# A change to a kernel

A Trainium2 kernel in Tile. Each change is traced through the code before it is run; then its result is given, and at the end why.

## The inputs

From the reference program:

~~~python
D_MODEL = 1024
BATCH = 1
SEQ = 512
DEPTH = 1
D_MIX = D_MODEL
D_GROUP = D_MIX // 4
HEAD_DIM = 64
N_HEADS = D_GROUP // HEAD_DIM
Q_BLOCK = 128
RWKV_LORA = 32
CONV_WIDTH = 4
LRU_C = 8.0
RMS_EPS = 1e-6
GN_EPS = 64e-5
N_RWKV_SHIFT = 3 * D_GROUP + 2 * RWKV_LORA
N_IN = 14 * D_GROUP + N_HEADS + 2 * RWKV_LORA
DEPTH_2 = 2
GRID_W = 64
CTX_LEN = 256
N_MIXERS = 4
GROUP_W = D_MODEL // N_MIXERS
MIX_W = N_MIXERS * GROUP_W
N_FOURIER = GROUP_W // HEAD_DIM
N_DIFF = GROUP_W // HEAD_DIM
DIFF_QK = HEAD_DIM // 2
DIFF_V = HEAD_DIM
N_NA = GROUP_W // HEAD_DIM
NA_KH_MAX = 8
NA_KW = 16
N_GMLP = GROUP_W // HEAD_DIM
CHUNK = 128
D_FF = 2816
CONV_W = 3
ROPE_BASE = 10000.0
EPS = 1e-6
IN_W = GROUP_W + 3 * GROUP_W + 3 * GROUP_W + 2 * GROUP_W
_drawn_inputs = setup_inputs
def setup_inputs(seed=0):
    out = dict(first_inputs(seed))
    for name, value in second_inputs(seed + 1).items():
        if name != "x":
            out[name + "_2"] = value
    return out
def setup_inputs(seed=0):
    import zlib
    import numpy as np
    out = dict(_drawn_inputs(seed))
    spreads = {}
    factors = {'rwkv_w2': 8.0,
     'rwkv_a0': 4.527,
     'rwkv_a2': 4.866,
     'rwkv_k_k': 4.205,
     'rwkv_k_a': 3.335,
     'rwkv_ln_g': 4.309,
     'rwkv_ln_b': 8.0,
     'lru_b_a': 8.0,
     'lru_b_x': 8.0,
     'g_mix_2': 8.0,
     'g_ffn_2': 6.663,
     'diff_qn_2': 8.0,
     'diff_kn_2': 8.0,
     'diff_lam_2': 8.0,
     'diff_subln_2': 64.0,
     'na_qn_2': 8.0,
     'na_kn_2': 8.0,
     'na_rpb_2': 64.0,
     'gmlp_norm_2': 8.0,
     'gmlp_b_2': 8.0,
     'ffn_conv_b_2': 7.089}
    for name, (base, spread) in spreads.items():
        noise = np.random.default_rng([zlib.crc32(name.encode()), seed]).standard_normal(out[name].shape)
        drawn = base * np.exp(spread * noise) if base else spread * noise
        out[name] = jnp.asarray(drawn.astype(out[name].dtype))
    for name, factor in factors.items():
        out[name] = (out[name] * factor).astype(out[name].dtype)
    return out
~~~

## The kernel

This version passes the check below. Parts that the changes do not touch are left out, as marked.

~~~python
import math
from contextlib import ExitStack, contextmanager
import numpy as np
import concourse.bass as bass
import concourse.tile as tile
from concourse import mybir
F32 = mybir.dt.float32
F32R = mybir.dt.float32r
BF16 = mybir.dt.bfloat16
AF = mybir.ActivationFunctionType
ALU = mybir.AluOpType
AX = mybir.AxisListType
P = 128
D = 1024
KT = 8
N = 512
NC_ = 256
G = 256
H = 4
DFF = 2816
NFF = 22
FF_CHUNKS = ((0, 6), (6, 6), (12, 5), (17, 5))
NEG = -1e30
KW0 = math.exp(-0.5)
RMS_EPS = 1e-6
GN_EPS = 64e-5
WIN0 = (0, 8, 24, 32)
OUT2 = (((2, 6, 7, 0, 1), (4, 5, 3)),) * 2
OUT_LATE = False
CON_STEPS = {4: "l", 7: "a", 9: "n"}
OUT1 = ((2, 3, 6, 7), (4, 5, 0, 1))
W_BUFS = dict(wr=3, wh=2, wl=2)
N_BUFS = 5
NORM_POOL = (6,)
FINAL_POOL = (1, 4, 6)
# ... lines 36 to 42 stand in the diff
SEQ_N = SEQ_E = SEQ_G = True
POOL_SPLIT = (("e1", "gm"), ())
M_BANKS = dict(dz=4, da="dz", nz=1, nf="nz", dt=1, nt="dt", ft="dt")
C1 = dict(norm_g=8, mu=7, w0=2, a0=2, k_k=2, k_a=2, r_k=2, ln_g=2, ln_b=2,
          conv0=2, conv1=2, conv2=2, conv3=2, conv_b=2, b_a=2, b_x=2, lam=2,
          final_g=8, b_forget=1)
C2 = dict(b_ada=48, g_mix=8, g_ffn=8, fc0=44, fc1=44, fc2=44, fcb=44, subln=1, nqn=1, nkn=1, gn=2)
R2 = dict(dqn=32, dkn=32, dlam=128)
def _offsets(spec):
    off, o = {}, 0
    for k, n in spec.items():
        off[k] = (o, n)
        o += n
    return off, o
C1_OFF, C1_N = _offsets(C1)
C2_OFF, C2_N = _offsets(C2)
R2_OFF, R2_N = _offsets(R2)
class Stream:
# ... lines 61 to 64 left out
class Kern:
    def __init__(self, ctx, tc, a, out, taps=None):
# ... lines 67 to 71 left out
        self.xp = pool("xp")
# ... lines 73 to 81 left out
    def nm(self, s="t"):
        self.uid += 1
        return f"{s}{self.uid}"
    @contextmanager
    def phase(self, name, banks, lanes):
        with self.tc.tile_pool(name="ps_" + name, bufs=1, space=bass.MemoryType.PSUM, reuse_waits="tile") as psp, \
                self.tc.tile_pool(name="wk_" + name, bufs=1, reuse_waits="tile") as work:
            self.psp, self.work, self.banks, self.lanes = psp, work, banks, lanes
            yield
    def ps(self, shape, tag):
        if tag == "ff":
            self.uid += 1
            tag = "mm" if self.uid % 4 == 0 else tag
        if isinstance(self.banks.get(tag), str):
            tag = self.banks[tag]
        if tag == "mm":
            return self.psm.tile(shape, F32, name=self.nm("ps"), tag="mm", bufs=2)
        return self.psp.tile(shape, F32, name=self.nm("ps"), tag=tag, bufs=self.banks[tag])
    def t2(self, n=512):
        if self.lane == "n":
            t = self.np.tile([P, 512], F32, name=self.nm("t2"), tag="t2", bufs=N_BUFS)
        else:
            t = self.work.tile([P, 512], F32, name=self.nm("t2"), tag="t2" + self.lane, bufs=self.lanes[self.lane])
        return t if n == 512 else t[:, :n]
    def small(self, shape, dt=F32, tag=None, bufs=8):
        return self.sm.tile(shape, dt, name=self.nm("sm"), tag=tag or "sm" + self.lane, bufs=bufs)
    def dma(self, out, in_):
        if out.dtype == F32R:
            out = out.bitcast(F32)
        if in_.dtype == F32R:
            in_ = in_.bitcast(F32)
        self.nc.sync.dma_start(out, in_)
# ... lines 114 to 116 left out
    def copy(self, out, in_):
        self.nc.any.tensor_copy(out, in_)
    def split(self, hi, lo, src, eng=None):
        self.nc.scalar.copy(hi, src)
        (eng or self.nc.vector).tensor_tensor(lo, src, hi.bitcast(F32), ALU.subtract)
    def weights(self, dram, nk):
        w, parts = nk * P, []
        for q in range(2):
            raw, hi, lo = (self.wtile(t, F32 if t == "wr" else F32R)[:, :w] for t in ("wr", "wh", "wl"))
            self.dma(raw, dram[:, q * w : (q + 1) * w])
            self.split(hi, lo, raw, self.weng)
            parts.append((hi, lo))
        return parts
    def wtile(self, tag, dt=F32):
        return self.wp.tile([P, 1024], dt, name=self.nm(tag), tag=tag, bufs=W_BUFS[tag])
    def proj_a(self, dram, rhs, evac, nk=KT, tag="mm", order=None):
        nc = self.nc
        parts = self.weights(dram, nk)
        for j in range(2):
            hi, lo = parts[j]
            acc = [self.ps([P, n], tag) for _, _, n in rhs]
            for q, k in enumerate(order or range(nk)):
                wh, wl = hi[:, k * P : (k + 1) * P], lo[:, k * P : (k + 1) * P]
                for s, (fh, fl, _) in enumerate(rhs):
                    nc.tensor.matmul(acc[s], wh, fh(k), start=(q == 0), stop=False)
                    nc.tensor.matmul(acc[s], wh, fl(k), start=False, stop=False)
                if not self.late:
                    for s, (fh, fl, _) in enumerate(rhs):
                        nc.tensor.matmul(acc[s], wl, fh(k), start=False, stop=(q == nk - 1))
            if self.late:
                for q, k in enumerate(order or range(nk)):
                    for s, (fh, fl, _) in enumerate(rhs):
                        nc.tensor.matmul(acc[s], lo[:, k * P : (k + 1) * P], fh(k), start=False, stop=(q == nk - 1))
            for s in range(len(rhs)):
                evac(j, s, acc[s])
    def proj_b(self, dram, groups, tag="mm", at=None, seq=False):
        nc = self.nc
        parts = self.weights(dram, KT)
        def step(bank, lhs, b, i, k, start, stop):
            fh, fl = lhs[2 * b + i]
            hi, lo = parts[k // 4]
            wh, wl = (t[:, (k % 4) * 256 : (k % 4 + 1) * 256] for t in (hi, lo))
# ... lines 159 to 161 left out
        if seq:
            for lhs, evac in groups:
                for b in range(len(lhs) // 2):
                    bank = self.ps([P, 2, 256], tag)
                    for i in range(2):
                        for k in range(KT):
                            step(bank, lhs, b, i, k, k == 0, k == KT - 1)
# ... lines 169 to 171 left out
        for lhs, evac, *t in groups:
            for b in range(len(lhs) // 2):
                banks.append((self.ps([P, 2, 256], t[0] if t else tag), lhs, b, evac))
        order = [(k,) for k in range(KT)] if at is not None else (range(4), range(4, KT))
        for ks in order:
            if at is not None and ks[0] in at:
                at[ks[0]]()
            for bank, lhs, b, evac in banks:
                for i in range(2):
                    for k in ks:
                        step(bank, lhs, b, i, k, k == 0 and i == 0, k == KT - 1 and i == 1)
                if at is None and ks[-1] == KT - 1:
                    evac(b, bank)
        if at is not None:
            for bank, lhs, b, evac in banks:
# ... lines 187 to 205 left out
    def consts(self):
        nc, cp, a = self.nc, self.cp, self.a
        self.c1 = self._ld(cp, "cols1", [P, C1_N])
        cc = cp.tile([P, KT, 2], F32, name="ccv")
        self.dma(cc, a["cc"])
# ... lines 211 to 220 left out
        sg = self.small([P, KT, 2], tag="sg", bufs=1)
        nc.scalar.activation(sg, cc, AF.Sigmoid)
        self.sc = cp.tile([P, KT, 32], F32, name="sc")
        nc.gpsimd.memset(self.sc, 0.0)
        nc.vector.tensor_tensor(self.sc[:, :, 0:2], cc, sg, ALU.mult)
        nc.scalar.activation(s1, s1, AF.Ln)
        nc.vector.tensor_scalar(s2, lam, -1.0, 0.0, ALU.mult, ALU.max)
        nc.vector.tensor_tensor(s2, s1, s2, ALU.subtract)
        nc.vector.tensor_scalar_mul(self.lam8, s2, 8.0)
    def consts2(self):
        nc, cp = self.nc, self.cp
        ld = lambda key, shape, src=None: self._ld(cp, key, shape, src)
        self.ident = ld("ident", [P, P])
        self.hsum = ld("hsum", [P, P])
        self.caus = cp.tile([P, 2, P], BF16, name="caus")
        self.identb = cp.tile([P, P], BF16, name="identb")
        nc.vector.tensor_copy(self.identb, self.ident)
        self.identr = cp.tile([P, P], F32R, name="identr")
        nc.vector.tensor_copy(self.identr, self.ident)
        self.cs64 = self._ld(cp, "cs64", [P, 256])
    def _ld(self, pool, key, shape, src=None, name=None):
        t = pool.tile(shape, F32, name=name or key)
        self.dma(t, self.a[key] if src is None else src)
# ... lines 244 to 247 left out
    def add_sq(self, s, k, key="ss", scale=1.0, first=None):
        sq = self.t2(s.n)
        self.nc.scalar.activation(sq, s.x[:, k, :], AF.Square, scale=scale)
        if (k == 0) if first is None else first:
# ... lines 252 to 263 left out
    def spread(self, s, r):
        tp = self.ps([P, s.n], self.ntag)
        for t in range(s.nt):
            self.nc.tensor.matmul(tp[:, t * P : (t + 1) * P], r[:, t : t + 1].to_broadcast([P, P]), self.ident,
                                  start=True, stop=True)
        out = self.t2(s.n)
        self.copy(out, tp)
# ... lines 271 to 278 left out
    def scale2(self, eng, out, x, col, r):
        if eng is self.nc.gpsimd:
# ... lines 281 to 284 left out
    def norm_split(self, s, gcol, hH, hL, mcol=None):
        nc = self.nc
        for k in range(KT):
            t = self.t2(s.n)
            self.scale2(nc.gpsimd if k in NORM_POOL else nc.vector, t, s.x[:, k, :], gcol(k), s.r)
            if mcol is None:
                self.split(hH[:, k, :], hL[:, k, :], t)
            else:
                nc.scalar.activation(hH[:, k, :], t, AF.Identity, bias=mcol(k))
                nc.vector.scalar_tensor_tensor(hL[:, k, :], t, mcol(k), hH[:, k, :].bitcast(F32),
                                               ALU.add, ALU.subtract)
    def xy(self, s):
        pool = self.xp if s.n == N else self.cxp
        return pool.tile([P, KT, s.n], F32, name=self.nm("xy"), tag="xy" + s.name, bufs=1)
    def load_x(self, s):
        s.x = self.xy(s)
        for k in range(0, KT, 2):
            self.dma(s.x[:, k : k + 2], s.xd[:, k : k + 2])
        for k in range(KT):
            self.add_sq(s, k)
    def store_x(self, s):
        s.xd = self.dp.tile([P, KT, s.n], F32, name=self.nm("xd"), tag="xd" + s.name, bufs=2)
        for k in range(0, KT, 2):
            self.dma(s.xd[:, k : k + 2], s.x[:, k : k + 2])
    def res(self, s, d):
        t = self.t2(s.n)
        self.dma(t, s.xd[:, d])
        return t
    def h_tiles(self, n, s="x"):
        pool = self.hp if n == N else self.cxp
        hH = pool.tile([P, KT, n], F32R, name=self.nm("hH"), tag="hH" + s, bufs=1)
        hL = pool.tile([P, KT, n], F32R, name=self.nm("hL"), tag="hL" + s, bufs=1)
        return hH, hL
    def transpose(self, out, in_):
        k = in_.partition_size() if hasattr(in_, "partition_size") else in_.shape[0]
        self.nc.tensor.transpose(out, in_, self.ident[:k, :k])
    def first_block(self, s, con, filler):
        nc, a = self.nc, self.a
        with self.phase("b1", dict(rw=3, at=2, ad=1), B_LANES):
# ... lines 324 to 327 left out
            self.dma(tmp, a["caus"])
# ... lines 329 to 335 left out
            steps = dict(rw=self.rwkv, ad=filler, fq=lambda: v.update(f=self.qkv(0, 1, 2, 0)), fo=lambda: self.fox(v["f"]),
                         sq=lambda: v.update(s=self.qkv(4, 5, 6, 2)), st=lambda: self.stick(v["s"]), lr=self.lru,
# ... lines 338 to 347 left out
        side = dict(l=lambda: self.load_x(con), a=lambda: self.rstd_a(con), n=con_norm)
# ... lines 349 to 361 left out
        for _ in self.out_split(s, a["wout1"], *OUT1, first, second, hook):
            pass
        self.tap("x1", s.x)
    def final_a(self, s):
# ... lines 366 to 368 left out
        for e, sums in enumerate((s.ss, s.sg)):
# ... lines 370 to 381 left out
    def final_norm(self, s):
        s.r1 = self.spread(s, s.r1)
        for k in range(KT):
# ... lines 385 to 388 left out
        for row, c in which:
# ... lines 390 to 395 left out
    def qkv(self, cq, ck, cv, row):
        nc, a = self.nc, self.a
        self.lane = "qkv"
        kt, v = ([self.t2() for _ in range(2)] for _ in range(2))
# ... lines 400 to 402 left out
        self.proj_a(a["win1"][ck], [self.hx], lambda j, s, acc: self.copy(kt[j], acc))
        self.proj_b(a["win1"][cv], [(self.lhs_x, lambda b, bank: self.copy(
# ... lines 405 to 407 left out
    def flip(self, p, nk, tag):
# ... lines 409 to 412 left out
        self.copy(pt[:, : nk * P], tp[:, : nk * P])
        return pt
    def pv_pair(self, pts, vals, g, out, grid=None, tag="at"):
        acc = self.ps([P, P], tag)
        for kt, v in enumerate(vals):
# ... lines 418 to 421 left out
        self.copy(out, acc if grid is None else grid(acc))
    def fox(self, qkv):
        nc = self.nc
        qp, kt, v = qkv
        self.lane = "at"
        for qt in range(4):
            nk = (qt + 1) * P
            pts = []
            for h in range(H):
                z = self.ps([P, 512], "at")
                nc.tensor.matmul(z[:, :nk], qp(h)[:, qt * P : (qt + 1) * P], kt(h)[:, :nk],
                                 start=True, stop=False)
                nc.tensor.matmul(z[:, :nk], self.sel[:, h : h + 1].to_broadcast([P, P]), self.cumr[:, :nk],
# ... lines 435 to 442 left out
                pts.append(self.flip(p, qt + 1, "at"))
# ... lines 444 to 446 left out
    def stick(self, qkv):
        nc = self.nc
        qp, kt, v = qkv
        self.lane = "at"
        for qt in range(4):
            nk = (qt + 1) * P
            pts = []
            for h in range(H):
                z = self.ps([P, 512], "at")
# ... lines 456 to 462 left out
                nc.vector.tensor_tensor_scan(keep[:, ::-1], keep[:, ::-1],
                                             self.zero.to_broadcast([P, nk]), 1.0, ALU.mult, ALU.add)
                nc.vector.tensor_tensor(beta[:, : nk - 1], beta[:, : nk - 1], keep[:, 1:nk], ALU.mult)
                pts.append(self.flip(beta, qt + 1, "at"))
# ... lines 467 to 469 left out
    def rwkv(self):
        nc, a = self.nc, self.a
        work = self.work
        self.lane = "rw"
        stmp = self.small([P, 4])
        self.dma(stmp, a["sel"])
        self.sel = self.small([P, 4], F32R, tag="sel", bufs=1)
        nc.vector.tensor_copy(self.sel, stmp)
        masks = work.tile([P, 704], BF16, name="masks")
        for i in (0, 352):
            t = self.t2(352)
            self.dma(t, a["masks"][:, i : i + 352])
            nc.vector.tensor_copy(masks[:, i : i + 352], t)
        gmask = masks[:, 0:256].rearrange("p (a t) -> p a t", a=2)
        lmask = masks[:, 256:704].rearrange("p (a t) -> p a t", a=7)
        lora = self.t2()
        self.dma(lora, a["lora"])
# ... lines 487 to 496 left out
        def ev_low(j, s, acc):
# ... lines 498 to 500 left out
            else:
# ... lines 502 to 511 left out
                self.cumr = self.work.tile([P, 512], F32R, name="cumr")
                nc.gpsimd.memset(self.cumr.bitcast(F32), 0.0)
                nc.scalar.activation(self.cumr[0:4, :], s1, AF.Copy, scale=-1.0)
                lo = self.t2()[0:4, :]
                nc.vector.scalar_tensor_tensor(self.cumr[32:36, :], s1, -1.0, self.cumr[0:4, :].bitcast(F32),
                                               ALU.mult, ALU.subtract)
# ... lines 518 to 523 left out
        pairs = [dict(hp=hp, r=fs["r", hp], k=fs["k", hp], v=fs["v", hp]) for hp in range(2)]
        for d in pairs:
            self.rwkv_operands(d, low["t"], lora)
        for d in pairs:
            self.rwkv_gram(d, gmask)
        self.rwkv_inverse(pairs, lmask)
        for d in pairs:
            self.rwkv_free(d)
        for b in range(4):
            for d in pairs:
                self.rwkv_block(d, b)
        for d in pairs:
            self.rwkv_finish(d)
    def rwkv_operands(self, d, low, lora):
# ... lines 538 to 540 left out
        t4 = lambda t: t.rearrange("p (b t) -> p b t", b=4)
# ... lines 542 to 545 left out
        ss = self.ps([P, N], "rw")
        nc.tensor.matmul(ss, self.hsum, sq, start=True, stop=True)
# ... lines 548 to 551 left out
        zw = self.ps([P, N], "rw")
# ... lines 553 to 555 left out
        za = self.ps([P, N], "rw")
# ... lines 557 to 560 left out
        on = self.ones
        for b in range(4):
            s = slice(b * P, (b + 1) * P)
            nc.vector.tensor_tensor_scan(cs[:, s], on, sg[:, s], 0.0, ALU.mult, ALU.add)
        mid = self.small([P, 4], tag="mid", bufs=2)
        fac = self.small([P, 4], tag="fac", bufs=2)
        nc.vector.tensor_copy(mid, t4(cs)[:, :, 63])
        nc.vector.tensor_tensor(fac, t4(cs)[:, :, 127], mid, ALU.subtract)
        nc.vector.tensor_tensor(fac[:, 0:3], fac[:, 0:3], mid[:, 1:4], ALU.add)
        nc.scalar.activation(fac, fac, AF.Exp, scale=-KW0)
        nc.vector.tensor_tensor(t4(cs), t4(cs), mid.rearrange("p (b o) -> p b o", o=1).to_broadcast([P, 4, P]),
                                ALU.subtract)
        nc.vector.tensor_tensor(sg, cs, sg, ALU.subtract)
# ... lines 574 to 586 left out
        bs = self.ps([P, N], "rw")
        nc.tensor.matmul(bs, self.hsum, bon, start=True, stop=True)
        nc.vector.tensor_tensor(bon, bs, v, ALU.mult)
        ar = self.work.tile([P, 4, 2, P], F32, name=self.nm("ar"), tag="ar", bufs=2)
        nc.gpsimd.tensor_tensor(ar[:, :, 0, :], t4(ea), t4(kk), ALU.mult)
        nc.gpsimd.tensor_tensor(ar[:, :, 1, :], t4(er), t4(r), ALU.mult)
        nc.vector.tensor_tensor(kk, kk, ra, ALU.mult)
        be = kk
        nc.vector.tensor_tensor(be, kk, eb, ALU.mult)
        ka = kt_
        nc.vector.tensor_tensor(ka, kt_, eb, ALU.mult)
        tok = {}
        for key, src in (("al", ar[:, :, 0]), ("be", t4(be)), ("ka", t4(ka)), ("v", t4(v))):
            tp = self.ps([P, N], "rw")
            for b in range(4):
                self.transpose(tp[:, b * P : (b + 1) * P], src[:, b])
            t = self.t2()
            self.copy(t, tp)
            tok[key] = t
        d.update(ar=ar, be=be, ka=ka, tok=tok, fac=fac, st=None,
                 tk=lambda key, h, b: tok[key][:, b * P + h * 64 : b * P + h * 64 + 64])
    def rwkv_gram(self, d, gmask):
# ... lines 609 to 621 stand in the diff
                    for i in range(2):
# ... lines 623 to 684 stand in the diff
        up, z, tk = d["up"], d["z"], d["tk"]
# ... lines 686 to 731 stand in the diff
        y8 = yt.rearrange("p (g i) -> p g i", i=64)
        bc = lambda t: t.rearrange("p (g o) -> p g o", o=1).to_broadcast([P, 8, 64])
        mean = self.small([P, 8])
        nc.vector.reduce_sum(mean, y8, AX.X)
        nc.vector.tensor_scalar_mul(mean, mean, 1.0 / 64)
        nc.vector.tensor_tensor(y8, y8, bc(mean), ALU.subtract)
        sq = self.t2()
        nc.scalar.activation(sq, yt, AF.Square)
        var = self.small([P, 8])
        nc.vector.reduce_sum(var, sq.rearrange("p (g i) -> p g i", i=64), AX.X)
        rs = self.rstd_small(var, 1.0 / 64, GN_EPS)
        nc.vector.tensor_tensor(y8, y8, bc(rs), ALU.mult)
        tp = self.ps([P, N], "rw")
        for b in range(4):
            self.transpose(tp[:, b * P : (b + 1) * P], yt[:, b * P : (b + 1) * P])
        yo = self.t2()
        nc.scalar.activation(yo, tp, AF.Identity, bias=col("ln_b"), scale=col("ln_g"))
        y = self.y[:, 4 + hp, :]
        nc.vector.tensor_tensor(y, yo, y, ALU.add)
    def lru(self):
# ... lines 752 to 754 left out
        self.dma(lw, a["lruw"])
# ... lines 756 to 782 left out
            nc.vector.tensor_tensor_scan(self.y[:, 6 + j, :], av, ii, 0.0, ALU.mult, ALU.add)
        self.proj_a(a["win1"][13], [self.hx], ev)
    def col2(self, key, j=0):
        o, n = C2_OFF[key]
        return self.c2[:, o + j : o + j + 1]
    def row2(self, key):
        o, n = R2_OFF[key]
        return self.r2[:, o : o + n]
    def layer_consts(self, li):
        a, cp = self.a, self.lp
        self.c2 = cp.tile([P, C2_N], F32, name=self.nm("c2"), tag="c2", bufs=2)
        self.dma(self.c2, a["cols2"][li])
    def layer_rows(self, li):
        self.r2 = self.lp.tile([P, R2_N], F32, name=self.nm("r2"), tag="r2", bufs=1)
        self.dma(self.r2, self.a["rows2"][li])
    def ada(self, li):
        nc, a = self.nc, self.a
        self.lane = "n"
# ... lines 801 to 815 stand in the diff
            self.transpose(tp, row)
            o = C2_OFF["b_ada"][0] + 4 * g
            nc.vector.tensor_tensor(mod[:, 4 * g : 4 * g + 4, :], tp.rearrange("p (j c) -> p j c", c=32)[:, :, 0:2],
                                    self.c2[:, o : o + 4].rearrange("p (j o) -> p j o", o=1).to_broadcast([P, 4, 2]),
                                    ALU.add)
        return self.c2, mod, self.gain_mod(mod)
    def ada_rows(self, li):
        nc, a = self.nc, self.a
        mod = self.lp.tile([P, 48, 2], F32, name=self.nm("mod"), tag="mod", bufs=2)
        nc.gpsimd.memset(mod, 0.0)
        v = self.work.tile([P, 2, D], F32, name="cr")
        self.dma(v, a["ccr"])
        nc.scalar.activation(v, v, AF.Silu)
        for t in range(48):
            w = self.work.tile([P, D], F32, name=self.nm("wr"), tag="adw", bufs=2)
            self.dma(w, a["wadaT"][t])
            for i in range(2 if t < 16 else 1):
                out = self.work.tile([P, D], F32, name=self.nm("ado"), tag="ado", bufs=1)
                nc.vector.tensor_tensor_reduce(out, w, v[:, i], 1.0, 0.0, ALU.mult, ALU.add, mod[:, t, i : i + 1])
        o, n = C2_OFF["b_ada"]
        nc.vector.tensor_tensor(mod, mod, self.c2[:, o : o + n].rearrange("p (j o) -> p j o", o=1)
                                .to_broadcast([P, n, 2]), ALU.add)
        return self.c2, mod, self.gain_mod(mod)
    def gain_mod(self, mod):
        nc = self.nc
        g = self.lp.tile([P, 2, KT, 2], F32, name=self.nm("gmod"), tag="gmod", bufs=2)
        for q, (key, m) in enumerate((("g_mix", 1), ("g_ffn", 4))):
            o = C2_OFF[key][0]
            nc.vector.scalar_tensor_tensor(
                g[:, q], mod[:, m * 8 : m * 8 + 8, :], 1.0,
                self.c2[:, o : o + 8].rearrange("p (c o) -> p c o", o=1).to_broadcast([P, 8, 2]),
# ... lines 847 to 850 left out
    def modulated(self, s, q, m):
        s.hH, s.hL = self.h_tiles(s.n, s.name)
        g = self.gmod[:, q, :, s.idx]
        if s.r1 is not None:
            g = self.lp.tile([P, KT], F32, name=self.nm("gf"), tag="gf", bufs=1)
# ... lines 856 to 858 left out
    def second_block(self, lat, con):
        nc, tc, a = self.nc, self.tc, self.a
        for li in range(2):
# ... lines 862 to 865 left out
            with self.phase(f"m{li}", M_BANKS, M_LANES):
                self.mp = self.work
# ... lines 868 to 870 left out
                def side(*steps):
                    def run():
                        lane, self.lane, self.ntag = self.lane, "n", "nz"
                        for st in steps:
                            st()
# ... lines 876 to 891 left out
                at = ({K_A: side(na_)}, {K_B: side(nb_)})
                v = {}
                def d0():
                    v["d0"] = self.diff_first(li, d, [lat, con] if last else [con, lat], at, side(bufs))
# ... lines 896 to 907 left out
                def gm():
# ... lines 909 to 922 left out
            with self.phase(f"f{li}", dict(ff=6), {}):
                self.ffn(li, streams)
                self.tap(f"xo_{li}", lat.x)
                if last:
                    for k in range(0, KT, 2):
                        self.dma(self.out[:, k : k + 2], lat.x[:, k : k + 2])
# ... lines 929 to 933 left out
    def joint(self, tag, bufs, dt=F32, w=N + NC_, pool=None):
        return (pool or self.mp).tile([P, w], dt, name=self.nm(tag), tag=tag, bufs=bufs)
    def rhs(self, s):
        return (lambda k: s.hH[:, k, :], lambda k: s.hL[:, k, :], s.n)
    def lhs(self, s):
# ... lines 939 to 977 left out
    def out_split(self, s, dram, ra, rb, first, second, hook=lambda i: None):
# ... lines 979 to 981 left out
        def piece(o, ks):
            w = len(ks) * P
            raw, hi, lo = (self.wtile(t, F32 if t == "wr" else F32R)[:, :w] for t in ("wr", "wh", "wl"))
            self.dma(raw, dram[:, o : o + w])
            self.split(hi, lo, raw, self.weng)
            acc = self.ps([P, s.n], "mm")
            for q, k in enumerate(ks):
                wh, wl = hi[:, q * P : (q + 1) * P], lo[:, q * P : (q + 1) * P]
# ... lines 990 to 993 left out
        runs = [(d, ra, lambda d, acc: first(d, acc, False)) for d in ra] + [(d, rb, second) for d in ra] + \
            [(d, ra + rb, lambda d, acc: first(d, acc, True)) for d in rb]
        o = 0
        for i, (d, ks, ev) in enumerate(runs):
# ... lines 998 to 1005 left out
    def fourier(self, li, streams):
        nc, a = self.nc, self.a
        self.lane = "n"
        self.proj_a(a["win2a"][li, 0], [self.rhs(s) for s in streams],
                    lambda j, q, acc: self.copy(streams[q].y[:, j, :], acc))
        for s in streams:
            m = s.n // 2
            tabs = [self.wtile("wr")[:, : 4 * m] for _ in range(s.nt // 2)]
            for u, t in enumerate(tabs):
                self.dma(t, a["dft" + s.name][u])
            part = lambda tt, o, w: tabs[tt // 2][:, o + tt % 2 * w : o + (tt % 2 + 1) * w]
            for j in range(2):
                pf = [self.t2().rearrange("p (i d) -> p i d", i=2) for _ in range(s.nt // 2)]
                for t in range(s.nt // 2):
# ... lines 1020 to 1023 left out
                    self.copy(pf[t], pp)
                c = self.ps([P, m + 1], "mm")
                sn = self.ps([P, m - 1], "mm")
# ... lines 1027 to 1029 left out
                for tt in range(s.nt):
                    nc.tensor.matmul(sn, pf[tt // 2][:, tt % 2, P:256], part(tt, 2 * m + 2, m - 1),
                                     start=(tt == 0), stop=(tt == s.nt - 1))
                sb = self.t2(m)[:, 1:]
                nc.scalar.copy(sb, sn)
                y = s.y[:, j, :]
                nc.vector.tensor_tensor(y[:, 1:m], c[:, 1:m], sb, ALU.subtract)
                nc.vector.tensor_tensor(y[:, m + 1 : s.n][:, ::-1], c[:, 1:m], sb, ALU.add)
                nc.scalar.copy(y[:, 0 : m + 1 : m], c[:, 0 : m + 1 : m])
    def gmlp(self, li, streams):
        nc, a = self.nc, self.a
        self.lane = "n"
        self.proj_a(a["win2a"][li, 1], [self.rhs(s) for s in streams],
                    lambda j, q, acc: self.copy(streams[q].y[:, 6 + j, :], acc))
        ws = self.mp.tile([P, 512], F32, name=self.nm("gws"), tag="gws", bufs=1)
        self.dma(ws, a["gws"][li])
        bs = self.mp.tile([P, 256], F32, name=self.nm("gbs"), tag="gbs", bufs=1)
        self.dma(bs, a["gbs"][li])
        fs = []
        def evv(s):
            def ev(b, bank):
                f = self.t2()
                self.copy(f.rearrange("p (i d) -> p i d", i=2), bank)
                fs.append((s, b, f))
            return ev
        self.proj_b(a["win2b"][li, 6], [(self.lhs(s), evv(s), *TAG_G[s.idx]) for s in streams], seq=SEQ_G)
        for t in [f for _, _, f in fs[::-1]] + [s.y[:, 6:8, :] for s in streams]:
            nc.scalar.activation(t, t, AF.Gelu_apprx_tanh)
        for s, b, f in fs:
# ... lines 1059 to 1068 left out
            for j in range(2):
                nc.vector.scalar_tensor_tensor(t[:, j], acc[:, j], self.col2("gn", j),
                                               bs[:, j * P : (j + 1) * P].rearrange("p (o q) -> p o q", o=1)
                                               .to_broadcast([P, 2, P]), ALU.mult, ALU.add)
# ... lines 1073 to 1081 left out
    def head_scale(self, out, src, r, nh):
        w = src.shape[1] // nh
        self.nc.vector.tensor_tensor(out.rearrange("p (h d) -> p h d", h=nh), src.rearrange("p (h d) -> p h d", h=nh),
                                     r.rearrange("p (h o) -> p h o", o=1).to_broadcast([P, nh, w]), ALU.mult)
    def diff_setup(self, li, lat, con, ctx_out):
        nc = self.nc
        self.lane = "d"
        dp = self.work
# ... lines 1090 to 1097 left out
        nc.vector.tensor_tensor(lam, es[:, 0:1], es[:, 1:2], ALU.subtract)
# ... lines 1099 to 1103 left out
        sn = dp.tile([P, 4, 2, 32], F32, name=self.nm("rsn"), tag="rsn", bufs=1)
        bc = lambda x, w: x.rearrange("p (o d) -> p o d", o=1).to_broadcast([P, 4, w])
        for q in range(2):
            self.dma(cs[:, :, q], self.a["rope"][:, 0])
            self.dma(sn[:, :, q], self.a["rope"][:, 1])
            nc.vector.tensor_tensor(cs[:, :, q], cs[:, :, q], bc(gains[:, q], 32), ALU.mult)
            for e in range(2):
                half = sn[:, :, q, e * 16 : e * 16 + 16]
# ... lines 1112 to 1118 left out
        return dict(lat=lat, con=con, qs=qs, nlam=nlam, sub=sub, gains=gains, cs=cs, sn=sn, va=va)
    def diff_heads(self, d, s, b, bank, out=None):
        nc = self.nc
        cs, sn, gains = d["cs"], d["sn"], d["gains"]
# ... lines 1123 to 1126 left out
        o = self.t2() if out is None or s is d["lat"] else out
        h4 = lambda x: x.rearrange("p (a h d) -> p a h d", a=4, h=4)
        bc = lambda x, w: x.rearrange("p t a (o d) -> p (t a) o d", o=1).to_broadcast([P, 4, 4, w])
        if s is d["lat"]:
            tt = slice(2 * b, 2 * b + 2)
            nc.gpsimd.tensor_tensor(h4(o), h4(t), bc(cs[:, tt], 32), ALU.mult)
            t2 = self.t2()
            for e in range(2):
                nc.vector.tensor_tensor(h4(t2)[:, :, :, e * 16 : e * 16 + 16],
                                        h4(t)[:, :, :, (1 - e) * 16 : (1 - e) * 16 + 16],
                                        bc(sn[:, tt, :, e * 16 : e * 16 + 16], 16), ALU.mult)
            eih = lambda x, dims: x.rearrange("p (" + dims + " d) -> p e i d", e=2, i=2)
            dst = t if out is None else out
            nc.vector.tensor_tensor(eih(dst, "e i"), eih(o, "i e"), eih(t2, "i e"), ALU.add)
            return dst
        for i in range(2):
            hh = lambda x, dims: x.rearrange("p (" + dims + " h d) -> p i e h d", e=2, i=2, h=4)[:, i]
            nc.gpsimd.tensor_tensor(hh(o, "e i"), hh(t, "i e"), gains.rearrange("p a (o d) -> p a o d", o=1)
                                    .to_broadcast([P, 2, 4, 32]), ALU.mult)
        return o
    def diff_stack(self, d, s, b, o, ks, qst):
        nc = self.nc
        w = slice(s.off + b * 256, s.off + b * 256 + 256)
        for e, (dst, hs) in enumerate(((qst, slice(0, 2)), (ks, slice(0, 3, 2)))):
# ... lines 1151 to 1153 left out
            st = self.work.tile([P, 8, 3, 32], F32R, name=self.nm("hl"), tag="hl", bufs=2)
            nc.scalar.copy(st[:, :, hs], src.to_broadcast([P, 8, 2, 32]))
            nc.vector.tensor_tensor(st[:, :, 2 - e], src[:, :, 0], st[:, :, 0].bitcast(F32), ALU.subtract)
            for m in range(0, 4, 2):
                tp = self.ps([P, 2, 256], "dt")
                for j in range(2):
                    for i in range(2):
                        nc.tensor.matmul(tp[0:96, j, i * P : (i + 1) * P],
                                         st[:, 4 * i + m + j].rearrange("p a d -> p (a d)"), self.identr,
                                         start=True, stop=True)
                self.copy(dst[0:96, m : m + 2, w], tp[0:96])
    def diff_operands(self):
        ks, qst = (self.work.tile([P, 4, N + NC_], F32R, name=self.nm(t), tag=t, bufs=1) for t in ("ks", "qst"))
        self.nc.gpsimd.memset(ks[96:99].bitcast(F32), 1.0)
        return ks, qst
    def diff_first(self, li, d, order, at, bufs):
# ... lines 1170 to 1172 left out
        for q, s in enumerate(order):
            def evqk(b, bank, s=s):
                self.diff_stack(d, s, b, self.diff_heads(d, s, b, bank), ks, qst)
            def evv(b, bank, s=s):
                t = s.off // P + 2 * b
                self.copy(va[:, t : t + 2], bank)
            self.proj_b(a["win2b"][li, 0], [(self.lhs(s), evqk)], at={} if q else at[0])
            if q:
                bufs()
            self.proj_b(a["win2b"][li, 2], [(self.lhs(s), evv)], tag=TAG_V[q], at=None if q else at[1])
# ... lines 1183 to 1232 left out
        nm = sum(s.nt for s in qs)
# ... lines 1234 to 1455 left out
    runs = [(d, ra) for d in ra] + [(d, rb) for d in ra] + [(d, ra + rb) for d in rb]
# ... lines 1457 to 1460 left out
def _win1(w):
    z = lambda n: np.zeros((D, n), w.dtype)
    c = lambda o, n=G: w[:, o : o + n]
    rw = 2052
# ... lines 1465 to 1529 left out
    row = np.concatenate([np.asarray(src[k]).reshape(-1) for k in R2])
# ... lines 1531 to 1545 left out
def _arrays2(i):
# ... lines 1547 to 1560 left out
    up = i["ffn_up_2"].reshape(2, D, 2, NFF, P).transpose(0, 1, 3, 2, 4).reshape(2, D, 2 * DFF)
# ... lines 1562 to 1568 left out
    gb = i["gmlp_b_2"].reshape(2, 2, 2, P)
    a["gbs"] = np.stack([np.repeat(b.transpose(1, 0, 2), 64, axis=0).reshape(P, 256) for b in gb])
    return a
def _const2():
# ... lines 1573 to 1581 left out
    for name, n in (("x", N), ("c", NC_)):
        q = np.arange(n)
        ang = 2.0 * np.pi * (np.outer(q, q) % n) / n
        sc = 1.0 / math.sqrt(64 * n)
# ... lines 1586 to 1627 left out
        block.instructions = ins
# ... lines 1629 to 1657 left out
~~~

## The check

Each version is built for the chip and then run in the instruction-level simulator with its race detector on. The run must end, and the outputs must be finite and agree with the reference within bounds. A version can fail by a data race, a semaphore race, a deadlock, NaN or inf, wrong values, a read of memory that it has not written, or a refusal by the build. The simulator fills memory that was never written with NaN and refuses most reads of bytes that still belong to an earlier tile. Tile gives a tile its slot at its first write; tiles of one tag take their slots in the order in which the code first writes them, while other ready work may be reordered; a deadlock over slots is found when the kernel is built.

## Change 1, to the kernel above

~~~diff
--- before.py
+++ after.py
@@ -36,7 +36,7 @@
 K_A, K_B = 2, 3
 B_ORDER = "rw sq st fq lr g4 g2 g6 ad fo g0"
 M_ORDER = ("d0 e1 a0 n0 na d1 a1 fo gm", "d0 a0 n0 e1 d1 a1 na gm fo")
-B_LANES = dict(rw=29, at=4, qkv=5)
+B_LANES = dict(rw=22, at=4, qkv=5, wa=4)
 M_LANES = dict(d=7, na=4)
 TAG_V = ("dz", "dz")
 TAG_N, TAG_E, TAG_G = ((), ()), ((), ()), ((), ())
@@ -609,13 +609,12 @@
         nc = self.nc
         ar, be, ka, tk = d["ar"], d["be"], d["ka"], d["tk"]
         t4 = lambda t: t.rearrange("p (b t) -> p b t", b=4)
-        d["gb"] = [self.work.tile([P, 4, 2, P], F32, name=self.nm("gb"), tag="gb", bufs=4) for _ in range(2)]
-        d["gk"] = [t4(self.t2()) for _ in range(2)]
-        z = d["z"] = self.t2().rearrange("p (b h i) -> p b h i", b=4, h=2)
+        gb = d["gb"] = self.work.tile([P, 8, 2, P], F32, name=self.nm("gb"), tag="gb", bufs=2)
+        z, yk = (self.t2().rearrange("p (b h i) -> p b h i", b=4, h=2) for _ in range(2))
         gm = gmask.rearrange("p (o a) t -> p o a t", o=1).to_broadcast([P, 2, 2, P])
         for h in range(2):
             c = slice(h * 64, h * 64 + 64)
-            ga = t4(self.t2())
+            ga, gk = t4(self.t2()), t4(self.t2())
             for src in (be, ka):
                 for b in range(0, 4, 2):
                     g = self.ps([P, 2, 2, P], "rw")
@@ -623,62 +622,70 @@
                         nc.tensor.matmul(g[:, i], src[c, (b + i) * P : (b + i + 1) * P], ar[c, b + i],
                                          start=True, stop=True)
                     if src is be:
-                        nc.vector.tensor_tensor(d["gb"][h][:, b : b + 2], g, gm, ALU.mult)
+                        nc.vector.tensor_tensor(gb[:, 4 * h + b : 4 * h + b + 2], g, gm, ALU.mult)
                     else:
-                        for o, m in ((ga, 0), (d["gk"][h], 1)):
+                        for o, m in ((ga, 0), (gk, 1)):
                             nc.vector.tensor_tensor(o[:, b : b + 2], g[:, :, m],
                                                     gmask[:, m : m + 1].to_broadcast([P, 2, P]), ALU.mult)
-            zp = self.ps([P, 4, 64], "rw")
-            for b in range(4):
-                nc.tensor.matmul(zp[:, b], ga[:, b], tk("v", h, b), start=True, stop=True)
-            nc.scalar.copy(z[:, :, h], zp)
+            zp = self.ps([P, 2, 4, 64], "rw")
+            for e, m in enumerate((ga, gk)):
+                for b in range(4):
+                    nc.tensor.matmul(zp[:, e, b], m[:, b], tk("v", h, b), start=True, stop=True)
+            nc.scalar.copy(z[:, :, h], zp[:, 0])
+            nc.scalar.copy(yk[:, :, h], zp[:, 1])
+        kv = self.t2()[:, :192].rearrange("p (b i) -> p b i", b=3)
+        kp = self.ps([P, 3, 64], "rw")
+        for b in range(3):
+            for h in range(2):
+                nc.tensor.matmul(kp[h * 64 : h * 64 + 64, b], tk("ka", h, b), tk("v", h, b), start=True, stop=True)
+        nc.vector.tensor_tensor(kv, kp, d["fac"][:, 0:3].rearrange("p (b o) -> p b o", o=1).to_broadcast([P, 3, 64]),
+                                ALU.mult)
+        d.update(z=z, yk=yk, kv=kv)
     def rwkv_inverse(self, pairs, lmask):
         nc = self.nc
-        halves = (slice(0, 64), slice(64, 128))
-        c4 = lambda x: x.to_broadcast([P, 4, 64])
-        t4 = lambda t: t.rearrange("p (b t) -> p b t", b=4)
-        two = lambda: self.t2().rearrange("p (h b t) -> p h b t", h=2, b=4)
-        idc = c4(lmask[:, 6:7])
+        lo, hi = halves = (slice(0, 64), slice(64, 128))
+        c8 = lambda x: x.to_broadcast([P, 8, 64])
+        t8 = lambda: self.t2().rearrange("p (u t) -> p u t", u=8)
+        idc = c8(lmask[:, 6:7])
         def prod(lhs, rhs):
-            out = self.ps([P, 4, 64], "rw")
-            for b in range(4):
+            out = self.ps([P, 8, 64], "rw")
+            for u in range(8):
                 for q in halves:
-                    nc.tensor.matmul(out[q, b], lhs[q, b], rhs(q, b), start=True, stop=True)
+                    nc.tensor.matmul(out[q, u], lhs[q, u], rhs(q, u), start=True, stop=True)
             return out
-        heads = []
         for d in pairs:
-            cu, cl, gd = two(), two(), two()
-            d["up"] = [t4(self.t2()) for _ in range(2)]
-            for h in range(2):
-                nc.gpsimd.memset(d["up"][h][64:128, :, 0:64], 0.0)
-                for q in halves:
-                    nc.gpsimd.tensor_copy(gd[q, h], d["gb"][h][q, :, 0, q])
-                heads.append((d["gb"][h], d["up"][h], cu[:, h], cl[:, h], gd[:, h]))
+            d["cu"], d["cl"], d["gd"] = t8(), t8(), t8()
+            d["up"] = self.work.tile([P, 8, P], F32, name=self.nm("up"), tag="up", bufs=2)
+            nc.gpsimd.memset(d["up"][64:128, :, 0:64], 0.0)
+            for q in halves:
+                nc.gpsimd.tensor_copy(d["gd"][q], d["gb"][q, :, 0, q])
         for l in range(6):
-            for gb, up, cuh, clh, gd in heads:
-                an, xx = (t[:, i] for t in (two(),) for i in range(2))
-                nc.gpsimd.tensor_tensor(an, gd, c4(lmask[:, l : l + 1]), ALU.mult)
+            for d in pairs:
+                cu, cl = d["cu"], d["cl"]
+                an = t8()
+                nc.gpsimd.tensor_tensor(an, d["gd"], c8(lmask[:, l : l + 1]), ALU.mult)
                 if l == 0:
-                    nc.vector.tensor_tensor(cuh, idc, an, ALU.subtract)
-                    nc.vector.tensor_tensor(clh, idc, prod(an, lambda q, b: self.ident[q, q]), ALU.subtract)
+                    nc.vector.tensor_tensor(cu, idc, an, ALU.subtract)
+                    nc.vector.tensor_tensor(cl, idc, prod(an, lambda q, u: self.ident[q, q]), ALU.subtract)
                     continue
-                self.copy(xx, prod(an, lambda q, b: clh[q, b]))
-                tx = prod(cuh, lambda q, b: xx[q, b])
-                px = prod(xx, lambda q, b: cuh[q, b])
-                nc.vector.tensor_tensor(clh, clh, tx, ALU.subtract)
-                nc.vector.tensor_tensor(cuh, cuh, px, ALU.subtract)
-        lo, hi = halves
-        for gb, up, cuh, clh, _ in heads:
+                xx = t8()
+                self.copy(xx, prod(an, lambda q, u: cl[q, u]))
+                tx = prod(cu, lambda q, u: xx[q, u])
+                px = prod(xx, lambda q, u: cu[q, u])
+                nc.vector.tensor_tensor(cl, cl, tx, ALU.subtract)
+                nc.vector.tensor_tensor(cu, cu, px, ALU.subtract)
+        for d in pairs:
+            cu, cl, gb, up = d["cu"], d["cl"], d["gb"], d["up"]
             for q in halves:
-                nc.gpsimd.tensor_copy(up[q, :, q], cuh[q])
-            xp = self.ps([P, 4, 64], "rw")
-            for b in range(4):
-                nc.tensor.matmul(xp[hi, b], gb[lo, b, 0, hi], clh[lo, b], start=True, stop=True)
-            xx = two()[:, 0]
+                nc.gpsimd.tensor_copy(up[q, :, q], cu[q])
+            xp = self.ps([P, 8, 64], "rw")
+            for u in range(8):
+                nc.tensor.matmul(xp[hi, u], gb[lo, u, 0, hi], cl[lo, u], start=True, stop=True)
+            xx = t8()
             self.copy(xx[hi], xp[hi])
-            px = self.ps([P, 4, 64], "rw")
-            for b in range(4):
-                nc.tensor.matmul(px[lo, b], xx[hi, b], cuh[hi, b], start=True, stop=True)
+            px = self.ps([P, 8, 64], "rw")
+            for u in range(8):
+                nc.tensor.matmul(px[lo, u], xx[hi, u], cu[hi, u], start=True, stop=True)
             nc.scalar.activation(up[lo, :, hi], px[lo], AF.Copy, scale=-1.0)
     def rwkv_free(self, d):
         nc = self.nc
@@ -686,46 +693,47 @@
         up0 = self.ps([P, 4, 2, 64], "rw")
         for h in range(2):
             for b in range(4):
-                nc.tensor.matmul(up0[:, b, h], up[h][:, b], z[:, b, h], start=True, stop=True)
+                nc.tensor.matmul(up0[:, b, h], up[:, 4 * h + b], z[:, b, h], start=True, stop=True)
         d["u0"] = self.t2().rearrange("p (b h i) -> p b h i", b=4, h=2)
         nc.scalar.activation(d["u0"], up0, AF.Copy, scale=-1.0)
         atp = self.ps([P, 4, P], "rw")
         for h in range(2):
             for b in range(4):
-                nc.tensor.matmul(atp[h * 64 : h * 64 + 64, b], tk("al", h, b), up[h][:, b], start=True, stop=True)
+                nc.tensor.matmul(atp[h * 64 : h * 64 + 64, b], tk("al", h, b), up[:, 4 * h + b], start=True, stop=True)
         d["at"] = self.t2().rearrange("p (b t) -> p b t", b=4)
         nc.scalar.activation(d["at"], atp, AF.Copy, scale=-1.0)
         d["yt"] = self.t2()
     def rwkv_block(self, d, b):
         nc, work = self.nc, self.work
-        tok, tk, fac, st, u0 = d["tok"], d["tk"], d["fac"], d["st"], d["u0"]
+        tk, fac, st, u0, kv = d["tk"], d["fac"], d["st"], d["u0"], d["kv"]
         y4 = d["yt"].rearrange("p (b h i) -> p b h i", b=4, h=2)
+        halves = (slice(0, 64), slice(64, 128))
         if st is None:
             u = u0[:, 0]
         else:
             upz = self.ps([P, 2, 64], "rw")
-            nc.tensor.matmul(upz, d["at"][:, b, :], st, start=True, stop=True)
+            for h, q in enumerate(halves):
+                nc.tensor.matmul(upz[:, h], d["at"][q, b, :], st[q], start=True, stop=True)
             u = work.tile([P, 2, 64], F32, name=self.nm("u"), tag="u", bufs=3)
             nc.vector.tensor_tensor(u, u0[:, b], upz, ALU.add)
         if b < 3:
-            s = slice(b * P, (b + 1) * P)
-            sp = self.ps([P, P], "rw")
-            nc.tensor.matmul(sp, tok["be"][:, s], u, start=True, stop=False)
-            nc.tensor.matmul(sp, tok["ka"][:, s], tok["v"][:, s], start=False, stop=True)
-            sn = work.tile([P, P], F32, name=self.nm("sn"), tag="sn", bufs=5)
             if st is None:
-                nc.vector.scalar_tensor_tensor(sn, sp, fac[:, b : b + 1], self.hsum, ALU.mult, ALU.mult)
+                base = kv[:, 0]
             else:
-                nc.vector.tensor_tensor(sn, st, sp, ALU.add)
-                nc.vector.scalar_tensor_tensor(sn, sn, fac[:, b : b + 1], self.hsum, ALU.mult, ALU.mult)
+                base = work.tile([P, 64], F32, name=self.nm("sb"), tag="sb", bufs=2)
+                nc.vector.scalar_tensor_tensor(base, st, fac[:, b : b + 1], kv[:, b], ALU.mult, ALU.add)
+            sp = self.ps([P, 64], "rw")
+            for h, q in enumerate(halves):
+                nc.tensor.matmul(sp[q], tk("be", h, b), u[:, h], start=True, stop=True)
+            sn = work.tile([P, 64], F32, name=self.nm("sn"), tag="sn", bufs=4)
+            nc.vector.scalar_tensor_tensor(sn, sp, fac[:, b : b + 1], base, ALU.mult, ALU.add)
             d["st"] = sn
         yp = self.ps([P, 2, 64], "rw")
-        for h in range(2):
-            nc.tensor.matmul(yp[:, h], d["gk"][h][:, b], tk("v", h, b), start=(h == 0), stop=False)
-            nc.tensor.matmul(yp[:, h], d["gb"][h][:, b, 1, :], u[:, h], start=False, stop=(h == 1 and st is None))
-        if st is not None:
-            nc.tensor.matmul(yp.rearrange("p h i -> p (h i)"), d["ar"][:, b, 1, :], st, start=False, stop=True)
-        nc.scalar.copy(y4[:, b], yp)
+        for h, q in enumerate(halves):
+            nc.tensor.matmul(yp[:, h], d["gb"][:, 4 * h + b, 1, :], u[:, h], start=True, stop=(st is None))
+            if st is not None:
+                nc.tensor.matmul(yp[:, h], d["ar"][q, b, 1, :], st[q], start=False, stop=True)
+        nc.vector.tensor_tensor(y4[:, b], yp, d["yk"][:, b], ALU.add)
     def rwkv_finish(self, d):
         nc, hp, yt = self.nc, d["hp"], d["yt"]
         col = lambda key: self.col1(key, hp)
@@ -801,15 +809,12 @@
         mod = self.lp.tile([P, 48, 2], F32, name=self.nm("mod"), tag="mod", bufs=2)
         for g in range(12):
             acc = self.ps([P, P], "ad")
-            for k0 in range(0, KT, 2):
-                w = self.wtile("wr")
-                self.dma(w.rearrange("p (k c) -> p k c", k=2), a["wada"][g, k0 : k0 + 2].rearrange("k p c -> p k c"))
-                for i in range(2):
-                    k = k0 + i
-                    for j in range(4):
-                        nc.tensor.matmul(acc[32 * j : 32 * j + 32, :], self.sc[:, k, :],
-                                         w[:, i * 512 + j * P : i * 512 + (j + 1) * P],
-                                         start=(k == 0), stop=(k == KT - 1))
+            for k in range(KT):
+                w = self.work.tile([P, 512], F32, name=self.nm("wa"), tag="wa", bufs=self.lanes["wa"])
+                self.dma(w, a["wada"][g, k])
+                for j in range(4):
+                    nc.tensor.matmul(acc[32 * j : 32 * j + 32, :], self.sc[:, k, :], w[:, j * P : (j + 1) * P],
+                                     start=(k == 0), stop=(k == KT - 1))
             row = self.work.tile([P, P], F32, name=self.nm("row"), tag="row", bufs=1)
             self.copy(row, acc)
             tp = self.ps([P, P], "ad")
~~~

### Trace

1. Hunks in order.
- `B_LANES`: lane "rw" drops from 29 to 22 slots of `[P, 512]` fp32; new lane `wa=4`.
- `rwkv_gram`: `gb` becomes one `[P, 8, 2, P]` tile per pair (bufs 2); `gk` is local; new `yk`, `kv`; `zp` grows to `[P, 2, 4, 64]`; new PSUM `kp`.
- `rwkv_inverse`: both heads share `[P, 8, 64]` tiles; `up` moves to tag "up", bufs 2; `an`, `xx` are separate tiles.
- `rwkv_free`: indices `4 * h + b`.
- `rwkv_block`: state becomes `[P, 64]`; `upz`, `sp`, `yp` are written per half; tags "sb" (2), "sn" (4).
- `ada`: weights come through tag "wa", one `k` per DMA.

2. SBUF growth per partition. Lane "rw": -7 × 2048 = -14336. "gb": 4 × 4096 before, 2 × 8192 after, 0. "up": +2 × 4096 = +8192. "wa": +4 × 2048 = +8192. "sn": 5 × 512 to 4 × 256 = -1536. "sb": +512. Net +1024 bytes. The total cannot be formed, since the pools are left out.

3. PSUM sizes. `zp` is 2 × 4 × 64 × 4 = 2048 bytes, `prod` 8 × 64 × 4 = 2048, `xp` and `px` the same: one bank each. `kp` is 768 bytes. With `rw=3`, `tx` and `px` hold two banks while `prod(an, ...)` has been drained into `xx`. Three suffice.

4. Lane "rw" with 22 slots: does it deadlock? Printed long-lived tiles per pair after operands: four `tok`, `be`, `ka`, which is 12 for two pairs. Gram of pair 0 adds `z`, `yk`, `kv` and transient `ga`, `gk`, giving about 17; `be` and `ka` then free. During the inverse each pair holds `tok["al"]`, `tok["be"]`, `z`, `yk`, `kv`, `cu`, `cl`, `gd` (16 for both), because `tok["ka"]` and `tok["v"]` are last read in `kp`; `an` and `xx` make 18. In `rwkv_free`, `cu`, `cl`, `gd` are gone and `u0`, `at`, `yt` arrive. The peak inside `rwkv_operands` lies in lines left out, so that count is open.

5. "gb", "up", "sn", "sb". Two pairs take the two "gb" slots and the two "up" slots; no third tile exists. "sn": b=0 writes two tiles, b=1 reads them and writes two more (4), b=2 reuses those of b=0, whose last readers are the `ar` matmuls of b=1, issued before. "sb" is read only by the `sn` line of its own call, so 2 slots cycle.

6. Writes before reads. `gb[:, 4*h+b : 4*h+b+2]` covers 0:2, 2:4, 4:6, 6:8. `yk[:, :, h]` is written for both h. `kp[h*64 : h*64+64, b]` covers all partitions for b=0..2. `up` gets its lower-left block by memset, the diagonals by `tensor_copy`, the upper-right by the last activation. `xx[hi]` alone is written and alone read. Every new read has its writer.

7. Values. Old state: `(st + be^T u + ka^T v) * fac`, masked by `hsum` to diagonal blocks. New: `base = st * fac + kv` with `kv = kp * fac`, then `sn = sp * fac + base`. Same sum, with head h on partitions `q`. For b=0, `base = kv[:, 0]` matches. `upz[:, h]` contracts over `q` only, which equals the block-diagonal product. `yk` replaces the `gk` matmul.

8. Written-bits of `yp` for b≥1. Order: h=0 start, h=0 accumulate, h=1 start, h=1 accumulate. The second `start=True` clears the bank's bits after the h=0 group has ended, and data stays. `zp` and `kp` use single matmuls. No group loses its sum.

9. Row tiles in one bank: `upz`. For b=1, `upz = self.ps([P, 2, 64], "rw")` is 512 bytes in one bank. The first matmul has `d["at"][0:64, 1, :]` and `st[0:64]`: K=64 on rows 0-63, M=128, output `upz[:, 0]` on partitions 0-127. The next has `d["at"][64:128, 1, :]` and `st[64:128]`: rows 64-127, output `upz[:, 1]` on the same 128 partitions, columns 64-127 of the same bank. These are two row tiles writing the same bank and all four quadrants. The Trainium skill, "PSUM — Partial Sum Buffer", states that different row tiles may not access one bank at once, that software must synchronise them, and that disjoint columns still collide. Does anything order them? They are neighbours on TensorE, with no reader between and disjoint bytes. The Trainium skill, "TensorE: Matmul & The Clock Gate", states that matmuls on different row groups run concurrently, starting a few ns apart. Tile gives two TensorE instructions queue order only. The old code used one K=128 matmul, `nc.tensor.matmul(upz, d["at"][:, b, :], st, ...)`. Nothing separates the pair: a bank conflict, repeated for b=1, 2, 3 and both pairs.

10. The same question for `prod`. `out[q, u]` from `lhs[q, u]`: rows 0-63 write partitions 0-63, rows 64-127 write partitions 64-127. The quadrants are disjoint, so the two row tiles do not meet in a bank × quadrant. `xp[hi, u]` uses rows `lo` only and `px[lo, u]` rows `hi` only. `sp[q]` and `kp` use K=128 with column tiles on disjoint partitions. In gram each `g` takes one `c`. These close on the partition slices.

11. `yp` again. For b≥1 it takes a K=128 matmul, rows 0-63, a K=128 matmul, rows 64-127. The two half tiles have a full-array matmul between them, and the hazard comes later in the same call.

12. VectorE operands. `kv`, `sn` and `y4` lines each take one PSUM input, and all SBUF inputs start at partition 0. `base` is all SBUF with an fp32 pointer scalar. GpSimd lines touch SBUF only.

13. `ada`. `w` is `[P, 512]` from `a["wada"][g, k]`, the slice the old rearrange loaded per k. `acc[32*j : 32*j+32]` gives each j its own quadrant, so four `start=(k == 0)` groups are independent. Four "wa" slots cycle over 96 loads, each freed by its four matmuls. `phase("b1")` passes `B_LANES`, which holds "wa"; the call site of `ada` is left out.

14. Weighing. The `upz` pair of step 9 is unordered on every schedule and follows from printed lines. A slot deadlock (step 4) or lack of space (step 2) would be met earlier, at build, but the printed counts stay at about 18 of 22 and +1024 bytes. The forecast is a PSUM bank conflict at the first `upz`, b=1, pair 0.

Verdict before the run: it fails with a data race (chance of passing: 22 in 100).

### Result

The version failed with a data race.

~~~text
PsumBankConflict: PSUM bank conflict (core 0): PE WRITE(ps252_1558) and the earlier PE WRITE(ps252_1558) both use PSUM bank 2, partitions 0-31, and nothing orders them: the earlier instruction is PE instruction #1208 and engine PE is only synchronized with PE instructions through #1200. PSUM collision: two Tensor Engine matmuls from different row tiles (stationary operands at SBUF partitions 0 and 64, tiling mode 64x128) write the same PSUM bank quadrant (partitions 0-127 and 0-127) without ordering. The PE array runs different row tiles of one tiling mode concurrently; on trn2 this is NRT error 1004 (PSUM_COLLISION) at 4 or more fp32 columns per matmul and silently wrong sums at 1-2 columns.
Prior Instruction I-1559 :  PE Matmult wait:S[DVE_49]>=207 out=[dt.float32@ps252_1558_set:[[128, 128], [1, 64]]] in=[dt.float32@sn247_1543_set:[[64, 64], [1, 64]], dt.float32@t2239_1514_set+128:[[512, 64], [1, 128]]] start_tensor_calc=True stop_tensor_calc=True tile_size=(64, 128) tile_position=(0, 0) 
Current Instruction I-1560 :  PE Matmult out=[dt.float32@ps252_1558_set+64:[[128, 128], [1, 64]]] in=[dt.float32@sn247_1543_set+4096:[[64, 64], [1, 64]], dt.float32@t2239_1514_set+32896:[[512, 64], [1, 128]]] start_tensor_calc=True stop_tensor_calc=True tile_size=(64, 128) tile_position=(64, 0)  update:S[PE_49]+=2
~~~

## Trying a fix

Step 9 found this fault: I-1559 and I-1560 are the two `upz` matmuls, tiles (0, 0) and (64, 0), both in `ps252_1558`, bank 2. Here each row tile gets its own PSUM tile; step 11's `yp` mixes row tiles likewise and is split too.

~~~diff
--- before.py
+++ after.py
@@ -712,9 +712,9 @@
             u = u0[:, 0]
         else:
-            upz = self.ps([P, 2, 64], "rw")
+            u = work.tile([P, 2, 64], F32, name=self.nm("u"), tag="u", bufs=3)
             for h, q in enumerate(halves):
-                nc.tensor.matmul(upz[:, h], d["at"][q, b, :], st[q], start=True, stop=True)
-            u = work.tile([P, 2, 64], F32, name=self.nm("u"), tag="u", bufs=3)
-            nc.vector.tensor_tensor(u, u0[:, b], upz, ALU.add)
+                upz = self.ps([P, 64], "rw")
+                nc.tensor.matmul(upz, d["at"][q, b, :], st[q], start=True, stop=True)
+                nc.vector.tensor_tensor(u[:, h], u0[:, b, h], upz, ALU.add)
         if b < 3:
             if st is None:
@@ -729,10 +729,10 @@
             nc.vector.scalar_tensor_tensor(sn, sp, fac[:, b : b + 1], base, ALU.mult, ALU.add)
             d["st"] = sn
-        yp = self.ps([P, 2, 64], "rw")
         for h, q in enumerate(halves):
-            nc.tensor.matmul(yp[:, h], d["gb"][:, 4 * h + b, 1, :], u[:, h], start=True, stop=(st is None))
+            yp = self.ps([P, 64], "rw")
+            nc.tensor.matmul(yp, d["gb"][:, 4 * h + b, 1, :], u[:, h], start=True, stop=(st is None))
             if st is not None:
-                nc.tensor.matmul(yp[:, h], d["ar"][q, b, 1, :], st[q], start=False, stop=True)
-        nc.vector.tensor_tensor(y4[:, b], yp, d["yk"][:, b], ALU.add)
+                nc.tensor.matmul(yp, d["ar"][q, b, 1, :], st[q], start=False, stop=True)
+            nc.vector.tensor_tensor(y4[:, b, h], yp, d["yk"][:, b, h], ALU.add)
     def rwkv_finish(self, d):
         nc, hp, yt = self.nc, d["hp"], d["yt"]
~~~

Live PSUM tiles never share a bank, and a reused bank waits for its VectorE reader, so the two row tiles no longer meet. The three `rw` banks still suffice: each split tile is drained by its own add and waits for no other PSUM tile. SBUF is unchanged. The remaining risk is a full K=128 matmul followed by a K=64 one within one `yp`, or a later fault that the first one hid. Chance of passing: 82 in 100.

The patched version passed the check.

The run confirms that separate PSUM tiles per head remove the conflict at `upz`; the patched version was not run on a chip. It cures the fault: the heads' row tiles stay, each in its own bank. It gives up the single add per block for `u` and for `y4`, now one per head, and takes more turns of the three "rw" banks. The `yp` hunk was not tested alone, so its need is not proven. No other printed place shows the same slip.

## Why change 1 failed

The rule that decides the case is in the message and in the Trainium skill, "PSUM — Partial Sum Buffer": matmuls from different row tiles of one tiling mode must not write one bank quadrant unordered, and queue order does not separate them. At 64 fp32 columns, above the stated 4, a chip would raise error 1004. Before the change, the block-diagonal `[P, P]` state let one K=128 matmul form both heads of `upz`, so no second row tile existed.

`prod` also puts two row tiles in one bank, but `out[q, u]` gives them disjoint quadrants.

The trace in hindsight. Step 9 decided it and holds. The failing run reached the simulator, so the version was built: this settles the space total left open in step 2 and the slot peak left open in step 4, both of which rested on left-out lines. It also settles that `self.lanes["wa"]` resolves, which step 13 left on the unseen call site of `ada`. The patched version bears out the sums of step 7 within the check's bounds. Whether the `yp` order of step 11 would be reported stays open: the first run stopped at `upz`, and the patched version splits `yp`.

To carry over. When a K=128 matmul is split into matmuls on partition halves of its operands, check where each half writes. If the halves write the same PSUM quadrants of one bank, even in disjoint columns, they collide unless something beyond queue order separates them.
